# Neighbourhood attention: the swapped query operand is made on chip instead of stored and loaded a second time through DRAM

A Trainium2 kernel in raw Bass, reviewed for correctness before it was run.

## The reference

~~~python
import jax, jax.numpy as jnp
from jax import lax
import numpy as np
D_MODEL = 1024
BATCH = 1
SEQ = 1024
DEPTH = 2
GRID_W = 64
CTX_LEN = 256
N_MIXERS = 3
Q_BLOCK = 128
ROPE_THETA = 10000.0
NORM_EPS = 1e-6
GQA_HEAD_DIM = 128
GQA_HEADS = D_MODEL // GQA_HEAD_DIM
GQA_KV_HEADS = GQA_HEADS // 4
GQA_GROUP = GQA_HEADS // GQA_KV_HEADS
GQA_WIDTH = GQA_HEADS * GQA_HEAD_DIM
GQA_KV_WIDTH = GQA_KV_HEADS * GQA_HEAD_DIM
GQA_PROJ = 2 * GQA_WIDTH + 2 * GQA_KV_WIDTH
NA_HEAD_DIM = 64
NA_HEADS = D_MODEL // NA_HEAD_DIM
NA_WIDTH = NA_HEADS * NA_HEAD_DIM
NA_KH = 8
NA_KW = 16
NA_PROJ = 4 * NA_WIDTH
MLA_HEADS = 8
MLA_Q_LORA = 512
MLA_KV_LORA = 256
MLA_NOPE = 128
MLA_ROPE = 64
MLA_V = 128
MLA_WIDTH = MLA_HEADS * MLA_V
MLA_PROJ = MLA_Q_LORA + MLA_KV_LORA + MLA_ROPE + MLA_WIDTH
kernel_name = 'hybrid_gqa_natten_mla_prefix_dit'
def rms_norm(x, g):
    xf = x.astype(jnp.float32)
    y = xf * lax.rsqrt(jnp.mean(xf * xf, axis=-1, keepdims=True) + NORM_EPS)
    return (y * g.astype(jnp.float32)).astype(x.dtype)
def axial_rope_tables(n_tok, rot_dim):
    n_freq = rot_dim // 4
    inv = ROPE_THETA ** (-jnp.arange(n_freq, dtype=jnp.float32) / n_freq)
    t = jnp.arange(n_tok)
    row = (t // GRID_W).astype(jnp.float32)
    col = (t % GRID_W).astype(jnp.float32)
    ang_r = row[:, None] * inv
    ang_c = col[:, None] * inv
    ang = jnp.concatenate([ang_r, ang_r, ang_c, ang_c], axis=-1)
    return jnp.cos(ang), jnp.sin(ang)
def apply_axial_rope(x, cos, sin):
    n_freq = x.shape[-1] // 4
    bshape = (cos.shape[0],) + (1,) * (x.ndim - 3) + (cos.shape[1],)
    xs = x.reshape(x.shape[:-1] + (2, 2, n_freq))
    rot = jnp.concatenate([-xs[..., 1:2, :], xs[..., 0:1, :]], axis=-2).reshape(x.shape)
    return x * cos.reshape(bshape).astype(x.dtype) + rot * sin.reshape(bshape).astype(x.dtype)
def blocked_attention(q, k, v, scale):
    b, n_q = q.shape[:2]
    nb = n_q // Q_BLOCK
    qb = jnp.moveaxis(q.reshape((b, nb, Q_BLOCK) + q.shape[2:]), 1, 0)
    def one_block(q_blk):
        s = jnp.einsum('bqkgd,bnkd->bkgqn', q_blk, k, preferred_element_type=jnp.float32) * scale
        p = jax.nn.softmax(s, axis=-1).astype(v.dtype)
        return jnp.einsum('bkgqn,bnkd->bqkgd', p, v)
    o = lax.map(one_block, qb)
    return jnp.moveaxis(o, 0, 1).reshape((b, n_q) + o.shape[3:])
def gqa_axial_mixer(h_lat, h_ctx, w_in, q_g, k_g, w_out, cos, sin, need_ctx):
    def project(h):
        b, n = h.shape[:2]
        q, k, v, g = jnp.split(h @ w_in, [GQA_WIDTH, GQA_WIDTH + GQA_KV_WIDTH, GQA_WIDTH + 2 * GQA_KV_WIDTH], axis=-1)
        q = rms_norm(q.reshape(b, n, GQA_KV_HEADS, GQA_GROUP, GQA_HEAD_DIM), q_g)
        k = rms_norm(k.reshape(b, n, GQA_KV_HEADS, GQA_HEAD_DIM), k_g)
        v = v.reshape(b, n, GQA_KV_HEADS, GQA_HEAD_DIM)
        return q, k, v, g
    q_l, k_l, v_l, g_l = project(h_lat)
    q_c, k_c, v_c, g_c = project(h_ctx)
    q_l = apply_axial_rope(q_l, cos, sin)
    k_l = apply_axial_rope(k_l, cos, sin)
    scale = GQA_HEAD_DIM ** -0.5
    o_l = blocked_attention(q_l, jnp.concatenate([k_c, k_l], axis=1), jnp.concatenate([v_c, v_l], axis=1), scale)
    y_l = (o_l.reshape(h_lat.shape[:2] + (GQA_WIDTH,)) * jax.nn.silu(g_l)) @ w_out
    if not need_ctx:
        return y_l, None
    o_c = blocked_attention(q_c, k_c, v_c, scale)
    y_c = (o_c.reshape(h_ctx.shape[:2] + (GQA_WIDTH,)) * jax.nn.silu(g_c)) @ w_out
    return y_l, y_c
def neighbourhood_mixer(h_lat, h_ctx, w_in, rpb, w_out, need_ctx):
    b, n = h_lat.shape[:2]
    rows = n // GRID_W
    kh = min(NA_KH, rows)
    kw = NA_KW
    def project(h):
        q, k, v, g = jnp.split(h @ w_in, [NA_WIDTH, 2 * NA_WIDTH, 3 * NA_WIDTH], axis=-1)
        sh = h.shape[:2] + (NA_HEADS, NA_HEAD_DIM)
        return q.reshape(sh), k.reshape(sh), v.reshape(sh), g
    q_l, k_l, v_l, g_l = project(h_lat)
    q_c, k_c, v_c, g_c = project(h_ctx)
    grid = (b, rows, GRID_W, NA_HEADS, NA_HEAD_DIM)
    qg, kg, vg = q_l.reshape(grid), k_l.reshape(grid), v_l.reshape(grid)
    scale = NA_HEAD_DIM ** -0.5
    row_start = jnp.clip(jnp.arange(rows) - kh // 2, 0, rows - kh)
    col_idx = jnp.clip(jnp.arange(GRID_W) - kw // 2, 0, GRID_W - kw)[:, None] + jnp.arange(kw)
    col_off = col_idx - jnp.arange(GRID_W)[:, None] + (NA_KW - 1)
    def row_block(r):
        rs = row_start[r]
        q_r = lax.dynamic_index_in_dim(qg, r, axis=1, keepdims=False)
        k_win = lax.dynamic_slice_in_dim(kg, rs, kh, axis=1)[:, :, col_idx]
        v_win = lax.dynamic_slice_in_dim(vg, rs, kh, axis=1)[:, :, col_idx]
        row_off = rs + jnp.arange(kh) - r + (NA_KH - 1)
        bias = rpb[:, row_off[None, :, None], col_off[:, None, :]]
        s_loc = jnp.einsum('bqhd,biqjhd->bhqij', q_r, k_win, preferred_element_type=jnp.float32) * scale + bias
        s_ctx = jnp.einsum('bqhd,bchd->bhqc', q_r, k_c, preferred_element_type=jnp.float32) * scale
        s = jnp.concatenate([s_loc.reshape(b, NA_HEADS, GRID_W, kh * kw), s_ctx], axis=-1)
        p = jax.nn.softmax(s, axis=-1).astype(v_l.dtype)
        p_loc = p[..., :kh * kw].reshape(b, NA_HEADS, GRID_W, kh, kw)
        p_ctx = p[..., kh * kw:]
        return jnp.einsum('bhqij,biqjhd->bqhd', p_loc, v_win) + jnp.einsum('bhqc,bchd->bqhd', p_ctx, v_c)
    o = lax.map(row_block, jnp.arange(rows))
    o = jnp.moveaxis(o, 0, 1).reshape(b, n, NA_WIDTH)
    y_l = (o * jax.nn.silu(g_l)) @ w_out
    if not need_ctx:
        return y_l, None
    o_c = blocked_attention(q_c[:, :, :, None, :], k_c, v_c, scale)
    y_c = (o_c.reshape(h_ctx.shape[:2] + (NA_WIDTH,)) * jax.nn.silu(g_c)) @ w_out
    return y_l, y_c
def mla_mixer(h_lat, h_ctx, w_in, q_g, kv_g, w_uq, w_ukv, w_out, cos, sin, need_ctx):
    def project(h, use_rope):
        b, n = h.shape[:2]
        c_q, c_kv, k_r, g = jnp.split(h @ w_in, [MLA_Q_LORA, MLA_Q_LORA + MLA_KV_LORA, MLA_Q_LORA + MLA_KV_LORA + MLA_ROPE], axis=-1)
        q = (rms_norm(c_q, q_g) @ w_uq).reshape(b, n, MLA_HEADS, MLA_NOPE + MLA_ROPE)
        kv = (rms_norm(c_kv, kv_g) @ w_ukv).reshape(b, n, MLA_HEADS, MLA_NOPE + MLA_V)
        q_nope, q_rope = q[..., :MLA_NOPE], q[..., MLA_NOPE:]
        k_nope, v = kv[..., :MLA_NOPE], kv[..., MLA_NOPE:]
        k_r = k_r[:, :, None, :]
        if use_rope:
            q_rope = apply_axial_rope(q_rope, cos, sin)
            k_r = apply_axial_rope(k_r, cos, sin)
        q = jnp.concatenate([q_nope, q_rope], axis=-1)
        k = jnp.concatenate([k_nope, jnp.broadcast_to(k_r, (b, n, MLA_HEADS, MLA_ROPE))], axis=-1)
        return q, k, v, g
    q_l, k_l, v_l, g_l = project(h_lat, True)
    q_c, k_c, v_c, g_c = project(h_ctx, False)
    scale = (MLA_NOPE + MLA_ROPE) ** -0.5
    o_l = blocked_attention(q_l[:, :, :, None, :], jnp.concatenate([k_c, k_l], axis=1), jnp.concatenate([v_c, v_l], axis=1), scale)
    y_l = (o_l.reshape(h_lat.shape[:2] + (MLA_WIDTH,)) * jax.nn.silu(g_l)) @ w_out
    if not need_ctx:
        return y_l, None
    o_c = blocked_attention(q_c[:, :, :, None, :], k_c, v_c, scale)
    y_c = (o_c.reshape(h_ctx.shape[:2] + (MLA_WIDTH,)) * jax.nn.silu(g_c)) @ w_out
    return y_l, y_c
def setup_inputs(seed: int = 0) -> dict:
    key = jax.random.key(seed)
    ks = jax.random.split(key, 24)
    f32 = jnp.float32
    D = D_MODEL
    n_a = len(range(0, DEPTH, N_MIXERS))
    n_b = len(range(1, DEPTH, N_MIXERS))
    n_c = len(range(2, DEPTH, N_MIXERS))
    def dense(k, shape):
        return jax.random.normal(k, shape, f32) * shape[-2] ** -0.5
    def gain(k, shape):
        return 1.0 + 0.05 * jax.random.normal(k, shape, f32)
    return {
        'x': jax.random.normal(ks[0], (BATCH, SEQ, D), f32),
        'c': jax.random.normal(ks[1], (BATCH, D), f32),
        'ctx': jax.random.normal(ks[2], (BATCH, CTX_LEN, D), f32),
        'c_ctx': jax.random.normal(ks[3], (D,), f32),
        'mod_w': 0.5 * dense(ks[4], (DEPTH, D, 3 * D)),
        'mod_b': 0.01 * jax.random.normal(ks[5], (DEPTH, 3 * D), f32),
        'norm_g': gain(ks[6], (DEPTH, D)),
        'final_g': gain(ks[7], (D,)),
        'ga_w_in': dense(ks[8], (n_a, D, GQA_PROJ)),
        'ga_q_g': gain(ks[9], (n_a, GQA_HEAD_DIM)),
        'ga_k_g': gain(ks[10], (n_a, GQA_HEAD_DIM)),
        'ga_w_out': dense(ks[11], (n_a, GQA_WIDTH, D)),
        'na_w_in': dense(ks[12], (n_b, D, NA_PROJ)),
        'na_rpb': 0.1 * jax.random.normal(ks[13], (n_b, NA_HEADS, 2 * NA_KH - 1, 2 * NA_KW - 1), f32),
        'na_w_out': dense(ks[14], (n_b, NA_WIDTH, D)),
        'mla_w_in': dense(ks[15], (n_c, D, MLA_PROJ)),
        'mla_q_g': gain(ks[16], (n_c, MLA_Q_LORA)),
        'mla_kv_g': gain(ks[17], (n_c, MLA_KV_LORA)),
        'mla_w_uq': dense(ks[18], (n_c, MLA_Q_LORA, MLA_HEADS * (MLA_NOPE + MLA_ROPE))),
        'mla_w_ukv': dense(ks[19], (n_c, MLA_KV_LORA, MLA_HEADS * (MLA_NOPE + MLA_V))),
        'mla_w_out': dense(ks[20], (n_c, MLA_WIDTH, D)),
    }
def reference(x, c, ctx, c_ctx, mod_w, mod_b, norm_g, final_g,
              ga_w_in, ga_q_g, ga_k_g, ga_w_out,
              na_w_in, na_rpb, na_w_out,
              mla_w_in, mla_q_g, mla_kv_g, mla_w_uq, mla_w_ukv, mla_w_out):
    n_lat = x.shape[1]
    cos_a, sin_a = axial_rope_tables(n_lat, GQA_HEAD_DIM)
    cos_m, sin_m = axial_rope_tables(n_lat, MLA_ROPE)
    xc = ctx
    for i in range(DEPTH):
        kind, j = i % N_MIXERS, i // N_MIXERS
        need_ctx = i < DEPTH - 1
        shift, scale, gate = jnp.split(jax.nn.silu(c) @ mod_w[i] + mod_b[i], 3, axis=-1)
        shift_c, scale_c, gate_c = jnp.split(jax.nn.silu(c_ctx) @ mod_w[i] + mod_b[i], 3, axis=-1)
        h = rms_norm(x, norm_g[i]) * (1.0 + scale[:, None]) + shift[:, None]
        hc = rms_norm(xc, norm_g[i]) * (1.0 + scale_c) + shift_c
        if kind == 0:
            y, yc = gqa_axial_mixer(h, hc, ga_w_in[j], ga_q_g[j], ga_k_g[j], ga_w_out[j], cos_a, sin_a, need_ctx)
        elif kind == 1:
            y, yc = neighbourhood_mixer(h, hc, na_w_in[j], na_rpb[j], na_w_out[j], need_ctx)
        else:
            y, yc = mla_mixer(h, hc, mla_w_in[j], mla_q_g[j], mla_kv_g[j], mla_w_uq[j], mla_w_ukv[j], mla_w_out[j], cos_m, sin_m, need_ctx)
        x = x + gate[:, None] * y
        if need_ctx:
            xc = xc + gate_c * yc
    return rms_norm(x, final_g)
_drawn_inputs = setup_inputs
def setup_inputs(seed=0):
    import zlib
    import numpy as np
    out = dict(_drawn_inputs(seed))
    spreads = {}
    factors = {'ctx': 3.382, 'mod_b': 8.0, 'norm_g': 8.0, 'ga_q_g': 8.0, 'ga_k_g': 8.0, 'na_rpb': 8.0}
    for name, (base, spread) in spreads.items():
        noise = np.random.default_rng([zlib.crc32(name.encode()), seed]).standard_normal(out[name].shape)
        drawn = base * np.exp(spread * noise) if base else spread * noise
        out[name] = __import__('jax').numpy.asarray(drawn.astype(out[name].dtype))
    for name, factor in factors.items():
        out[name] = (out[name] * factor).astype(out[name].dtype)
    return out
~~~

## The kernel before

This version passed the check below.

Parts that the change does not touch are left out, as marked.

~~~python
from contextlib import ExitStack, contextmanager
import numpy as np
import concourse.bass as bass
from concourse import mybir
ALU = mybir.AluOpType
ACT = mybir.ActivationFunctionType
F32 = mybir.dt.float32
F32R = mybir.dt.float32r
AX = mybir.AxisListType.X
P = 128
D = 1024
KT = D // P
NCTX, NLAT = 256, 1024
T = NCTX + NLAT
TT = T // P
CT = NCTX // P
GRID_W = 64
EPS = 1e-6
THETA = 10000.0
HD = 128
QH, KVH = 8, 2
GROUP = QH // KVH
NH, ND = 16, 64
KH, KW = 8, 16
ROWS = NLAT // GRID_W
MASKED = -1e30
BIAS_ROWS, BIAS_W = 2 * KH - 1, 2 * GRID_W - 1
STRIPS, HALVES = 4, 2
STRIP_W, KEY_W = GRID_W // STRIPS, 2 * KW
STRIP_KEYS = ROWS * KEY_W
KEY_ROWS = 12
LOCAL = KEY_ROWS * KEY_W
NKEYS = LOCAL + NCTX
KINDS = 3
KIND = (0, 1, 1, 2)
FIRST_COL = (0, 8, 24, 32)
PAIRS = NH // 2
UNITS = STRIPS * PAIRS
STEPS = 4 * UNITS
ALL_CHUNKS = [(0, NCTX), (NCTX, 512), (NCTX + 512, 512)]
LAT_CHUNKS = [(NCTX, 512), (NCTX + 512, 512)]
# ... lines 42 to 55 left out
AREA_H = (0, 80)
AREA_X = (80, 120)
AREA_MID = (120, 160)
AREA_W = (160, 199)
AREA_QKV = (80, 160)
AREA_SCRATCH = (120, 140)
AREA_TABLES = (184, 200)
AREA_STAGE = (184, 199)
AREA_CONST = (203.5, 207)
class Core:
    BASE = 17 * 1024
# ... lines 67 to 79 left out
    def ps(self, name, shape):
        return self.stack.enter_context(self.nc.psum_tensor(name, shape, F32))
    def sem(self, name):
        self.sems.append(self.nc.alloc_semaphore(name=name))
        return self.sems[-1]
    @contextmanager
    def block(self):
# ... lines 87 to 93 left out
        for sem in old:
            self.nc.release_semaphore(sem)
# ... lines 96 to 110 left out
class NormSteps:
    PARTS = [(0, NCTX, 1), (NCTX, NLAT, 0)]
# ... lines 113 to 143 left out
    def scale(self, dve, k):
        rb = self.rb.rearrange("p a n -> p (a n)")
        for j, (a, n, s) in enumerate(self.PARTS):
            if k >= 2:
                dve.wait_ge(self.los, 2 * (k - 2) + j + 1)
            dve.scalar_tensor_tensor(out=self.t_[:, k % 2, a:a + n], in0=self.xt[:, k, a:a + n],
                                     scalar=self.mod[:, self.l, 8 + k, s:s + 1],
                                     in1=rb[:, 512 * j:512 * j + n],
                                     op0=ALU.mult, op1=ALU.mult).then_inc(self.scaled, 1)
    def low(self, dve, k):
        for j, (a, n, s) in enumerate(self.PARTS):
            dve.wait_ge(self.his, 2 * k + j + 1)
# ... lines 156 to 174 left out
class SideVectors:
    def __init__(self, c, io, consts, tag, mod, cols, banks, rows, bufs, halves):
        self.io, self.consts, self.mod, self.cols, self.banks = io, consts, mod, cols, banks
        self.row, self.w, self.halves = rows, bufs, halves
# ... lines 179 to 199 left out
    def take_row(self, eng, u, copy):
        eng.wait_ge(self.mm, 2 * u + 2)
        if u >= len(self.row):
            eng.wait_ge(self.turned, u + 1 - len(self.row))
        copy(self.row[u % len(self.row)][:, :], self.banks[u % len(self.banks)][:, :]).then_inc(self.rows, 1)
    def turn(self, pe, u):
        pe.wait_ge(self.rows, u + 1)
        for m in range(4):
            last = pe.matmul(self.banks[u % len(self.banks)][:, 2 * m:2 * m + 2],
# ... lines 209 to 226 left out
def norm_and_first_projections(c, io, consts, xt, hi, lo, mod, cols, first, wbuf, qk, kd, khi, klo, vhi, vlo, inv, q_split, w):
# ... lines 228 to 230 left out
    NQK, N = QH + KVH, QH + KVH + KT
    G0, V0 = (QH + KVH + KVH) * HD, (QH + KVH) * HD
    RING = 6
    with c.scope(AREA_SCRATCH):
# ... lines 235 to 260 left out
        BESIDE = len(beside.halves)
# ... lines 262 to 268 left out
        GROUPS = (2, 0, 1)
# ... lines 270 to 287 left out
        with c.block() as block:
            @block.sync
            def _(sp):
# ... lines 291 to 306 left out
                def weights(pair):
# ... lines 308 to 311 left out
                    at = columns(2 * pair)
                    sp.dma_start(raw[:, :, :], w[:, at:at + 256].rearrange("(k p) n -> p k n", p=P)).then_inc(loaded, 16)
                def swap(m):
                    if m < QH:
                        sp.wait_ge(summed, m + 1)
# ... lines 317 to 455 left out
            def _(act):
# ... lines 457 to 494 left out
                for n in range(N):
# ... lines 496 to 502 left out
                    if n == NQK - 1:
                        act.wait_ge(summed, NQK)
                        act.copy(rows[0:64, :], sums[0:64, :]).then_inc(rows_out, 1)
                        act.copy(rows[64:96, 0:NCTX], sums[64:96, 0:NCTX]).then_inc(rows_out, 1)
                        act.wait_ge(turned, 1)
                        spots = rb[:, :].rearrange("p (b g) -> p b g", b=4)
# ... lines 509 to 528 left out
            def _(dve):
                def low(n):
                    half = slice((n % 2) * P, (n % 2 + 1) * P)
                    dve.wait_ge(w_hi, n - 1)
# ... lines 533 to 632 left out
BIAS_FILLS = sum(len(bias_gaps(f, r)) for f in range(HALVES) for r in range(8))
# ... lines 634 to 641 left out
def bias_space(sp, io, kind, spaced):
    shift = (0, -8, -16)[kind]
    for c in range(STRIP_W):
        k0 = (max(c - 8, 0), c, min(8 + c, 16))[kind]
        at = k0 + shift - c + GRID_W - 1
        sp.dma_start(io["bias_wide"][:, kind, c, :, k0:k0 + KW], io["bias"][:, :, at:at + KW]).then_inc(spaced, 16)
def bias_rows(sp, io, f, tabled):
    taps = io["bias_wide"].rearrange("h k c e w -> (h k) c (e w)")
# ... lines 650 to 654 left out
GQA_TILES = [(NCTX + P * j, T) for j in range(NLAT // P)] + [(P * j, NCTX) for j in range(CT)]
GQA_N = len(GQA_TILES)
GQA_GROUPS = GQA_N // 2
S_RING = 5
# ... lines 659 to 661 left out
CHUNKS_BEFORE = [sum(len(key_chunks(q)) for q in range(p)) for p in range(GQA_N + 1)]
CHUNKS = CHUNKS_BEFORE[-1]
# ... lines 664 to 680 left out
def grouped_attention(c, io, consts, qk, khi, klo, vhi, vlo, inv_qk, q_split, wa, w_out):
# ... lines 682 to 686 left out
    with c.scope(AREA_H, (170, 171)):
# ... lines 688 to 698 left out
        S, TB, O = c.ps("S", [P, S_RING, 512]), c.ps("TB", [P, 2, 512]), c.ps("O", [P, 512])
# ... lines 700 to 720 left out
        LAG = 3
        PRODUCT = 2 + LAG
        OUT = PRODUCT + 2
        TAIL = OUT - 1
# ... lines 725 to 729 left out
        with c.block() as block:
# ... lines 731 to 809 left out
            def _(dve):
# ... lines 811 to 821 left out
                def reciprocal(h, gr):
# ... lines 823 to 827 left out
                    dve.reciprocal(rec[:, q:q + 2], tot[:, q:q + 2]).then_inc(recd, 1)
                def low(h, p, k):
                    a, n = key_chunks(p)[k]
                    no = chunk_no(p, k)
# ... lines 832 to 943 left out
PSUM_BANKS = 8
PAIRS2 = [(kind, 2 * i) for i in range(KT // 2) for kind in "qg"] + [("k", 2 * i) for i in range(KT // 2)]
DIRECT = 2
NP2 = len(PAIRS2)
def pair_ops(j):
    if j < DIRECT:
        return ["A11", "A12", "A21", "A22"]
    return ["A11", "S1", "S2", "A12", "S3", "S4", "A22"] + (["A21"] if PAIRS2[j][0] == "k" else [])
OP0 = [sum(len(pair_ops(i)) for i in range(j)) for j in range(NP2 + 1)]
NOPS = OP0[NP2]
OP_OF = [(j, r, name) for j in range(NP2) for r, name in enumerate(pair_ops(j))]
SLOTS = 5
def pair_blocks(j):
    return [(0, 0), (0, 1), (1, 0), (1, 1)] if j < DIRECT else [(0, 0), (1, 1), (0, 1), (1, 0)]
def split_block(j, i, f):
    return 4 * sum(kind != "g" for kind, _ in PAIRS2[:j]) + pair_blocks(j).index((i, f))
def gate_block(j, i, f):
    return 4 * sum(kind == "g" for kind, _ in PAIRS2[:j]) + pair_blocks(j).index((i, f))
def item_of(j, i, f):
    before = sum(4 if kind == "k" else 2 for kind, _ in PAIRS2[:j])
    return before + (pair_blocks(j).index((i, f)) if PAIRS2[j][0] == "k" else i)
ITEM_DMAS = [{"q": 8, "k": 4, "g": 1}[kind] for kind, _ in PAIRS2 for _ in range(4 if kind == "k" else 2)]
def stored_by(item):
    return sum(16 * ITEM_DMAS[o] for o in range(item % 3, item, 3))
def combos_before(o):
    return sum(name[0] == "S" for _, _, name in OP_OF[:o])
def keys_before(j):
    return sum(kind == "k" for kind, _ in PAIRS2[:j])
def out_and_second_projections(c, io, consts, mod, qk, hi, lo, wa, w1, keys, bias0, w_out, w, w_out1):
    nc = c.nc
    ORDER = [*range(CT, TT), *range(CT)]
    N = TT
    wa_hi, wa_lo = wa
    w1_hi, w1_lo = w1
# ... lines 978 to 1025 left out
    with c.scope():
# ... lines 1027 to 1075 left out
        MOVING = {"A11": (part_of_h(hi, 0, 0), part_of_h(lo, 0, 0)), "A12": (part_of_h(hi, 1, 0), part_of_h(lo, 1, 0)),
                  "S4": (part_of_h(hi, 1, 1), part_of_h(lo, 1, 1)), "A22": (t4_hi, t4_lo), "S1": (t1_hi, t1_lo),
                  "S2": (t2_hi, t2_lo), "S3": (t3_hi, t3_lo)}
        BANK_RING = (0, 1, 3, 4, 5, 2)
# ... lines 1080 to 1087 left out
        VB = D // 256
        V_RING = (6, 7, 0, 1, 2, 3)
# ... lines 1090 to 1104 left out
        with c.block() as block:
            @block.sync
            def _(sp):
# ... lines 1108 to 1118 left out
                def first_weights():
                    sp.wait_ge(freed, 1)
                    for n in range(2):
                        half = slice(n * P, (n + 1) * P)
                        sp.dma_start(raws[0][:, :, half], w[:, half].rearrange("(k p) n -> p k n", p=P)).then_inc(first[n], 16)
                def spill():
                    sp.wait_ge(lod, N - CT)
                    for x, from_ in enumerate((hi, lo)):
                        sp.dma_start(io["b12"][x], part_of_h(from_, 0, 1).bitcast(F32)).then_inc(spilled, 16)
                def restore():
                    sp.wait_ge(mm2, OP0[NP2 - 1] + 5)
                    for x, to in enumerate((hi, lo)):
                        sp.dma_start(part_of_h(to, 0, 1).bitcast(F32), io["b12"][x]).then_inc(restored, 16)
                def weights(j):
# ... lines 1133 to 1136 left out
                    else:
                        sp.wait_ge(w2l, OP0[j - 1] - OP0[1])
                    at = columns(j)
                    sp.dma_start(raws[j % 2][:, :, :], w[:, at:at + 256].rearrange("(k p) n -> p k n", p=P)).then_inc(loaded[j % 2], 16)
                def v_weights(i):
                    if i == 0:
# ... lines 1143 to 1151 left out
                def store(j, i, f=None):
                    kind, m = PAIRS2[j][0], PAIRS2[j][1] + i
                    item = item_of(j, i, f or 0)
                    slot = item % 3
                    if kind == "g":
                        sp.wait_ge(outg, max(gate_block(j, i, x) for x in range(2)) + 1)
                        sp.dma_start(io["gl"][m, :, :], gstage[:, slot, 0:NLAT]).then_inc(stored[slot], 16)
                        return
                    if kind == "q":
                        sp.wait_ge(outl, max(split_block(j, i, x) for x in range(2)) + 1)
                    else:
                        sp.wait_ge(outl, split_block(j, i, f) + 1)
                    for low in range(2):
                        for a in range(2):
                            rows, other = slice(64 * low, 64 * low + 64), slice(64 * (1 - low), 64 * (1 - low) + 64)
                            from_ = stage[64 * a:64 * a + 64, slot, low * NLAT:low * NLAT + NLAT].bitcast(F32)
                            at = 2 * STRIP_KEYS + 256 * a if kind == "q" else STRIP_KEYS * a + 256 * f
                            from_ = from_.rearrange("p (s n) -> p s n", s=STRIPS)
                            sp.dma_start(io["kq"][m, :, rows, at:at + 256].rearrange("s p n -> p s n"), from_).then_inc(stored[slot], 16)
                            if kind == "q":
                                sp.dma_start(io["kq"][m, :, other, at + 512:at + 768].rearrange("s p n -> p s n"),
                                             from_).then_inc(stored[slot], 16)
                def store_ctx(j, i):
                    sp.wait_ge(ctl, 2 * keys_before(j) + i + 1)
                    for low in range(2):
                        for a in range(2):
                            sp.dma_start(io["kc"][PAIRS2[j][1] + i, 64 * low:64 * low + 64, a, :],
                                         cstage[64 * a:64 * a + 64, low, :].bitcast(F32)).then_inc(cst, 16)
                def v_store(u):
                    i, t = u // TT, u % TT
                    sp.wait_ge(vout, u + 1)
                    from_ = vstage[:, u % 3, :].bitcast(F32).rearrange("p (a n) -> p a n", a=2)
                    if t < CT:
                        sp.dma_start(io["vc"][2 * i:2 * i + 2, :, t, :].rearrange("a p n -> p a n"), from_).then_inc(vst[u % 3], 16)
                        return
                    for x in range(2):
                        row = 2 * (t - CT) + x
                        sp.dma_start(io["vd"][2 * i:2 * i + 2, row % 4, :, row // 4, :].rearrange("a c n -> c a n"),
                                     from_[GRID_W * x:GRID_W * x + GRID_W]).then_inc(vst[u % 3], 16)
                def last_weights(k):
                    if k == 0:
                        sp.wait_ge(mm2, NOPS)
                        for i in range(3):
                            sp.wait_ge(stored[i], stored_by(len(ITEM_DMAS) + (i - len(ITEM_DMAS)) % 3))
                        sp.wait_ge(cst, 64 * 2 * keys_before(NP2))
                    sp.dma_start(w1_raw[:, k, :], w_out1[k * P:(k + 1) * P, :]).then_inc(w1l[k], 16)
                def rest_of(j):
                    kind = PAIRS2[j][0]
                    if j < DIRECT:
                        store(j, 1)
# ... lines 1202 to 1220 left out
                for j in range(NP2):
# ... lines 1222 to 1227 left out
                    if j == NP2 - 1:
                        v_weights(0)
                    if PAIRS2[j][0] == "k":
                        store(j, 0, 0)
                        store_ctx(j, 0)
                restore()
                rest_of(NP2 - 1)
                v_weights(1)
                v_weights(2)
                def first_inputs():
                    sp.wait_ge(vmm, 3 * TT)
                    sp.wait_ge(vl, 4)
                    sp.wait_ge(w1g, KT)
                    sp.dma_start(keys[:, 0:NH * NCTX].rearrange("p (i a n) -> p i a n", i=PAIRS, a=2).bitcast(F32),
                                 io["kc"].rearrange("i p a n -> p i a n")).then_inc(early, 16)
                    sp.dma_start(keys[:, NH * NCTX:NH * NCTX + KQ].bitcast(F32), io["kq"][0, 0]).then_inc(early, 16)
                    sp.dma_start(bias0[:, :, NCTX:], io["bias_table"][0, KIND[0]]).then_inc(early, 16)
                for u in range(VB * TT):
                    v_store(u)
                    if u == TT:
                        v_weights(3)
                    if u == 3 * TT:
                        first_inputs()
                    if u % 2 == 1 and u // 2 < KT:
                        last_weights(u // 2)
                for i in range(3):
                    sp.wait_ge(vst[i], v_stored_by(VB * TT + (i - VB * TT) % 3))
                sp.wait_ge(early, 48)
            @block.tensor
            def _(pe):
                def gate_rows(s):
                    if s:
                        pe.wait_ge(gd, 1)
                    for k in range(KT):
                        last = pe.transpose(ps[:, 6 + k // 4, (k % 4) * P:(k % 4 + 1) * P],
                                            mod[:, 0, 16 + k, s:s + 1].broadcast_to([P, P]), consts["ident"][:, :])
                    last.then_inc(gt, 1)
                def turn(n):
                    pe.wait_ge(xnd, n + 1)
                    if n:
# ... lines 1268 to 1272 left out
                def step(n):
# ... lines 1274 to 1277 left out
                    for part in range(2):
                        for b in range(2):
                            cols = slice(512 * b, 512 * b + 512)
                            for k in range(4 * part, 4 * part + 4):
                                if n == 0 and part and b == 0:
# ... lines 1283 to 1389 left out
            def _(act):
# ... lines 1391 to 1431 left out
                def cast(o):
# ... lines 1433 to 1440 left out
                    else:
                        act.wait_ge(summed, combos_before(o) + 1)
                        from_ = wsum[:, o % SLOTS, :, :]
                    act.copy(whi[:, o % SLOTS, :, :], from_).then_inc(w2h, 1)
                def keep(j):
                    act.wait_ge(mm2, OP0[j] + 1)
# ... lines 1447 to 1449 left out
                def high(j, i, f):
                    kind = PAIRS2[j][0]
                    from_, slot = block_source(j, i, f), item_of(j, i, f) % 3
                    act.wait_ge(stored[slot], stored_by(item_of(j, i, f)))
                    if j < DIRECT:
                        act.wait_ge(mm2, OP0[j] + 2 * i + 2)
# ... lines 1456 to 1459 left out
                    if kind == "q":
                        act.activation(placed(stage[:, slot, 0:NLAT], f), strips(from_), ACT.Copy, scale=ND ** -0.5).then_inc(outh, 1)
                    elif kind == "g":
                        act.activation(placed(gstage[:, slot, 0:NLAT], f), strips(from_), ACT.Silu).then_inc(outg, 1)
                    else:
                        for s in range(STRIPS):
# ... lines 1466 to 1533 left out
            def _(dve):
# ... lines 1535 to 1552 left out
                def reciprocal(n):
                    dve.wait_ge(rtd, n + 1)
                    dve.reciprocal(inv[:, n:n + 1], root[:, n:n + 1]).then_inc(rcd, 1)
                def low(n):
                    dve.wait_ge(hid, n + 1)
                    dve.tensor_tensor(lo[:, :, tokens(n)], scaled[:, :, :], hi[:, :, tokens(n)], ALU.subtract).then_inc(lod, 1)
# ... lines 1559 to 1599 left out
                def w_low2(o):
# ... lines 1601 to 1606 left out
                    from_ = operand(j, name) if name[0] == "A" else wsum[:, o % SLOTS, :, :]
                    dve.tensor_tensor(wlo[:, o % SLOTS, :, :], from_, whi[:, o % SLOTS, :, :], ALU.subtract).then_inc(w2l, 1)
                def add16(j):
                    t = j - DIRECT
# ... lines 1611 to 1720 left out
            def _(pool):
# ... lines 1722 to 1726 left out
                def split(n):
# ... lines 1728 to 1730 left out
                    pool.wait_ge(first[n], 16)
                    pool.tensor_copy(to[0], from_).then_inc(firsth, 1)
                    pool.wait_ge(firsth, n + 1)
                    pool.tensor_tensor(to[1], from_, to[0], ALU.subtract).then_inc(firstl, 1)
                    pool.wait_ge(firstl, n + 1)
                def combine(o):
# ... lines 1737 to 1761 left out
                pool.wait_ge(g1d, 1)
                for k in range(KT):
                    pool.wait_ge(w1l[k], 16)
                    pool.tensor_tensor(w1_raw[:, k, :], w1_raw[:, k, :], gate1[:, :], ALU.mult).then_inc(w1g, 1)
                    pool.wait_ge(w1g, k + 1)
                    pool.tensor_copy(w1_hi[:, k, :], w1_raw[:, k, :]).then_inc(w1h, 1)
                    pool.wait_ge(w1h, k + 1)
                    pool.tensor_tensor(w1_lo[:, k, :], w1_raw[:, k, :], w1_hi[:, k, :], ALU.subtract).then_inc(w1d, 1)
                pool.memset(bias0[:, :, 0:NCTX], 0.0).then_inc(zeroed, 1)
                pool.wait_ge(zeroed, 1)
                pool.wait_ge(w1d, KT)
KQ = 2 * STRIP_KEYS + 4 * 256
def neighbourhood_and_out(c, io, consts, keys, bias0, w_hi, w_lo):
    nc = c.nc
    with c.scope((0, 80), (112, 134.5)):
        kc = keys[:, 0:NH * NCTX].rearrange("p (h n) -> p h n", h=NH)
        kq = keys[:, NH * NCTX:].rearrange("p (s n) -> p s n", s=2)
        with c.place((112, 134.5)):
            g = c.sb("gate_in1", [P, 3, 256])
            bias = [bias0, *(c.sb(f"bias_set{i}", [P, HALVES, NKEYS]) for i in (1, 2))]
            prob = c.sb("nprob", [P, 3, NKEYS])
            inv, o = (c.sb(f"n_{x}", [P, 256]) for x in ("inv", "o"))
        vs = c.sb("v_strip", [P, 2, 6, 256], F32R)
        pthi, ptlo = c.sb("npt_hi", [P, 2, 12, P], F32R), c.sb("npt_lo", [P, 2, 12, P], F32R)
        ohi, olo = c.sb("on_hi", [P, 2, PAIRS, 256], F32R), c.sb("on_lo", [P, 2, PAIRS, 256], F32R)
        half = consts["silu_pad"][:, :, :].rearrange("p k n -> p (k n)")
        x, work, gain = c.sb("x_strip", [P, D]), c.sb("x_work", [P, D]), c.sb("final_gain", [P, D])
        nm, sums, rec, ss, root, rinv = (consts["selector"][:, 8 * i:8 * i + 8] for i in range(6))
    with c.scope():
        S, TB = c.ps("nS", [P, 2, 512]), c.ps("nTB", [P, 2, 512])
        O, acc = c.ps("nO", [P, 2, 512]), c.ps("nacc", [P, 2, 512])
        gl, zero = c.sem("gain_in"), c.sem("bias_zeroed")
        qkl, vl = [c.sem(f"qk_in{i}") for i in range(2)], [c.sem(f"v_in{i}") for i in range(2)]
        bl = [c.sem(f"bias_in{i}") for i in range(3)]
        qkd, mxd, expd, recd, td, hid, lod = (c.sem(x_) for x_ in (
            "n_scores", "n_max", "n_exp", "n_recip", "n_turned", "n_pt_hi", "n_pt_lo"))
        pvd, halfd, invd, sumd, gid, od, ohd, old = (c.sem(x_) for x_ in (
            "n_pv", "n_half", "n_inv", "n_summed", "n_gate_inv", "n_gated", "n_o_hi", "n_o_lo"))
        om, xl, x2d, sqd, rtd, rcd, outd, st = (c.sem(x_) for x_ in (
            "l_mm", "x1_in", "x2_half", "x2_squared", "x2_rooted", "x2_recip", "x_out", "x_stored"))
        x_last, st_last = c.sem("x1_last_in"), [c.sem(f"x_last_stored{b}") for b in range(2)]
        LAG = 2
        PV = LAG + 3
        OUT = PV + 1
        O1 = 4
        TILES = STRIPS * HALVES
        SETS = 3
        def S_(a, n):
            return S[:, :, :].rearrange("p b n -> p (b n)")[:, a:a + n]
        def place(p):
            u = p // 4
            return u // PAIRS, u % PAIRS, (p // 2) % 2, p % 2, u % 2
        def key_pieces(p):
            _, i, a, f, slot = place(p)
            own = NH * NCTX + KQ * slot + STRIP_KEYS * a + P * f
            return [(512 - NCTX, NCTX, keys[:, NCTX * (2 * i + a):NCTX * (2 * i + a) + NCTX]),
                    (512, LOCAL, keys[:, own:own + LOCAL])]
        def turns(f, k):
            return [(0, 2, 8 + f), (2, 3, 3 * f)][k]
        def rows(a):
            return slice(64 * a, 64 * a + 64)
        def o_step(p):
            n = p - O1 - 32
            if not 0 <= n < 32 * STRIPS:
                return None
            return n // 16, (n // 8) % 2, n % 8
# ... lines 1828 to 1831 left out
        END = STEPS + 32 + O1 + 4
        with c.block() as block:
            @block.sync
            def _(sp):
                def bias_in(gr):
                    s, i, a, _, _ = place(2 * gr)
                    if gr >= SETS:
                        sp.wait_ge(mxd, 2 * (gr - SETS) + 2)
                    sp.dma_start(bias[gr % SETS][:, :, NCTX:], io["bias_table"][2 * i + a, KIND[s]]).then_inc(bl[gr % SETS], 16)
                def kq_in(u):
                    s, i, slot = u // PAIRS, u % PAIRS, u % 2
                    if u >= 2:
                        sp.wait_ge(qkd, 4 * (u - 2) + 4)
                    sp.dma_start(kq[:, slot, :].bitcast(F32), io["kq"][i, s]).then_inc(qkl[slot], 16)
                def vg_in(u):
                    s, i, slot = u // PAIRS, u % PAIRS, u % 2
                    if u >= 2:
                        sp.wait_ge(pvd, 2 * (u - 2) + 2)
                    for r in range(4):
                        sp.dma_start(vs[KEY_W * r:KEY_W * r + KEY_W, slot, 0:4, :].bitcast(F32),
                                     io["vd"][i, r, FIRST_COL[s]:FIRST_COL[s] + KEY_W]).then_inc(vl[slot], 16)
                    sp.dma_start(vs[:, slot, 4:6, :].bitcast(F32), io["vc"][i]).then_inc(vl[slot], 16)
                    if u >= 3:
                        sp.wait_ge(gid, 2 * (u - 3) + 2)
                    sp.dma_start(g[:, u % 3, :], io["gl"][i, :, s * 256:s * 256 + 256]).then_inc(vl[slot], 16)
                sp.sem_inc(qkl[0], 16)
                sp.sem_inc(bl[0], 16)
                bias_in(1)
                for u in range(UNITS):
                    if u + 1 < UNITS:
                        kq_in(u + 1)
                        bias_in(2 * u + 2)
                    vg_in(u)
                    if u + 1 < UNITS:
                        bias_in(2 * u + 3)
                    if u == PAIRS + 2:
                        sp.dma_start(gain[:, :], io["final_g"].rearrange("(a d) -> a d", a=1).broadcast_to([P, D])).then_inc(gl, 16)
            @block.tensor
            def _(pe):
                def scores(p):
                    s, i, a, f, slot = place(p)
                    if p % 4 == 0 and p:
                        pe.wait_ge(qkl[slot], 16 * (p // 8 + 1))
                    if p:
                        pe.wait_ge(mxd, p)
                    at = 2 * STRIP_KEYS + 256 * a + f * P
                    q1, q2 = kq[:, slot, at:at + P], kq[:, slot, at + 512:at + 512 + P]
                    for at, n, moving in key_pieces(p):
                        pe.matmul(S_(at, n), q1, moving, start=True, stop=False)
                        last = pe.matmul(S_(at, n), q2, moving, start=False, stop=True)
                    last.then_inc(qkd, 1)
                def turn(p, k):
                    _, _, _, f, _ = place(p)
                    b0, n, _ = turns(f, k)
                    if k == 0:
                        pe.wait_ge(expd, p + 1)
# ... lines 1888 to 1893 left out
                def product(gr, second):
                    _, _, a, _, slot = place(2 * gr)
                    hi, lo = (t[:, gr % 2, :, :].rearrange("p j q -> p (j q)") for t in (pthi, ptlo))
                    to = O[:, gr % 2, 0:256]
                    if not second:
# ... lines 1899 to 1902 left out
                        for r in range(2):
                            at = (2 * gr + r) % 8
                            pe.transpose(O[:, gr % 2, 256 + r * P:256 + (r + 1) * P],
                                         rec[:, at:at + 1].broadcast_to([P, P]), consts["ident"][:, :])
                        pe.wait_ge(lod, 4 * gr + 4)
                        if gr % 2 == 0:
                            pe.wait_ge(vl[slot], 96 * (gr // 4 + 1))
                    work_ = [[(4, 4, 0, 256), (5, 5, 0, 256), (1, 1, 0, 256)],
                             [(2, 2, 0, 256), (0, 0, 0, P), (3, 3, P, P)]][second]
                    for n, (j, v, at, width) in enumerate(work_):
                        stat = vs[:, slot, v, a * P:(a + 1) * P]
                        first, final = not second and n == 0, second and n == 2
                        pe.matmul(to[:, at:at + width], stat, hi[:, 256 * j + at:256 * j + at + width], start=first, stop=False)
                        last = pe.matmul(to[:, at:at + width], stat, lo[:, 256 * j + at:256 * j + at + width], start=False, stop=final)
                    if second:
                        last.then_inc(pvd, 1)
                def out_project(tile, b, k):
                    s, f = tile // 2, tile % 2
                    if f == 0 and b == 0:
                        pe.wait_ge(old, PAIRS * s + k + 1)
                    if k == 0 and tile:
                        pe.wait_ge(x2d, 2 * (tile - 1) + b + 1)
# ... lines 1925 to 1943 left out
            def _(act):
# ... lines 1945 to 1957 left out
                def fold(gr):
                    _, _, a, _, _ = place(2 * gr)
                    act.wait_ge(pvd, gr + 1)
                    if gr >= 2:
                        act.wait_ge(od, gr - 1)
                    act.copy(inv[rows(a), :], O[rows(a), gr % 2, 256:512]).then_inc(invd, 1)
                    act.copy(half[rows(a), :], O[rows(1 - a), gr % 2, 0:256]).then_inc(halfd, 1)
                def norm(tile):
                    act.wait_ge(x2d, 2 * tile + 2)
# ... lines 1967 to 2010 left out
            def _(dve):
# ... lines 2012 to 2025 left out
                def reciprocal(p):
                    dve.wait_ge(expd, p + 1)
                    dve.reciprocal(rec[:, p % 8:p % 8 + 1], sums[:, p % 8:p % 8 + 1]).then_inc(recd, 1)
                def low(p, k):
                    _, _, _, f, _ = place(p)
                    _, n, j = turns(f, k)
# ... lines 2032 to 2035 left out
                def unite(gr):
                    _, _, a, _, _ = place(2 * gr)
                    dve.wait_ge(halfd, gr + 1)
                    dve.tensor_tensor(half[rows(a), :], O[rows(a), gr % 2, 0:256], half[rows(a), :], ALU.add).then_inc(sumd, 1)
                def residual(tile, b):
                    dve.wait_ge(om, 16 * tile + 8 * b + 8)
                    cols = slice(512 * b, 512 * b + 512)
                    if tile < TILES - 1:
                        dve.wait_ge(xl, 16 * (tile + 1))
# ... lines 2045 to 2048 left out
                def finish(tile):
# ... lines 2050 to 2052 left out
                    for b in range(2):
                        cols = slice(512 * b, 512 * b + 512)
                        dve.scalar_tensor_tensor(out=work[:, cols], in0=x_of(tile)[:, cols], scalar=rinv[:, tile:tile + 1],
                                                 in1=gain[:, cols], op0=ALU.mult, op1=ALU.mult).then_inc(outd, 1)
                for p in range(END):
# ... lines 2058 to 2062 left out
                    if 0 <= q < STEPS:
                        low(q, 0)
                        low(q, 1)
                    if 0 <= p - 1 < STEPS:
                        reciprocal(p - 1)
                    done = o_step(p - 1)
                    if done and done[2] == PAIRS - 1:
                        residual(done[0], done[1])
                    done = o_step(p - 3)
                    if done and done[1] == 1 and done[2] == PAIRS - 1:
                        if done[0] == 0:
                            dve.wait_ge(gl, 16)
                        finish(done[0])
            @block.gpsimd
            def _(pool):
                for i in range(1, SETS):
                    pool.memset(bias[i][:, :, 0:NCTX], 0.0).then_inc(zero, 1)
                for gr in range(STEPS // 2):
                    s, i, a, _, slot = place(2 * gr)
                    pool.wait_ge(invd, gr + 1)
                    if a == 0:
                        pool.wait_ge(vl[slot], 96 * (gr // 4 + 1))
                    if gr >= 2:
                        pool.wait_ge(od, gr - 1)
                    pool.tensor_tensor(inv[rows(a), :], inv[rows(a), :], g[rows(a), gr // 2 % 3, :], ALU.mult).then_inc(gid, 1)
                    pool.wait_ge(gid, gr + 1)
                    pool.wait_ge(sumd, gr + 1)
                    if a == 0 and gr >= 2:
                        pool.wait_ge(old, gr // 2)
                    pool.tensor_tensor(o[rows(a), :], half[rows(a), :], inv[rows(a), :], ALU.mult).then_inc(od, 1)
                    if a == 1:
                        u = gr // 2
# ... lines 2095 to 2102 left out
def backbone(nc, io, stop=None):
    with ExitStack() as stack:
        c = Core(nc, stack)
        with c.scope(AREA_CONST):
            consts = {"ident": c.sb("ident", [P, P]), "ones": c.sb("ones", [P, 1]), "eps": c.sb("eps", [P, 1]),
                      "silu_cols": c.sb("silu_cols", [P, 16]), "silu_pad": c.sb("silu_pad", [P, KT, 32]),
                      "lane_sum": c.sb("lane_sum", [P, 2]), "selector": c.sb("selector", [P, 63])}
            mod, cols = c.sb("mod", [P, 2, 24, 2]), c.sb("cols", [P, 66])
            inv = c.sb("qk_inv", [P, QH + KVH, TT])
        def scratch(name, shape):
            return nc.dram_tensor(name, shape, F32).ap()
        io["x1"] = scratch("x1_scratch", [NLAT, D])
        io["bias_wide"] = scratch("bias_wide_scratch", [NH, KINDS, STRIP_W, BIAS_ROWS, KEY_W])
        io["bias_table"] = scratch("bias_scratch", [NH, KINDS, P, HALVES, LOCAL])
        io["gd"] = scratch("gate_scratch", [KT, P, T])
        io["kq"] = scratch("kq_scratch", [PAIRS, STRIPS, P, 2 * STRIP_KEYS + 4 * 256])
        io["kc"] = scratch("k_ctx_scratch", [PAIRS, P, 2, NCTX])
        io["vd"] = scratch("v_scratch", [PAIRS, 4, GRID_W, 4, 4 * ND])
        io["vc"] = scratch("v_ctx_scratch", [PAIRS, P, CT, 4 * ND])
        io["gl"] = scratch("gate1_scratch", [KT, P, NLAT])
        io["b12"] = scratch("b12_scratch", [2, P, 4, 512])
        with c.scope(AREA_H):
            hi, lo = c.sb("h_hi", [P, KT, T], F32R), c.sb("h_lo", [P, KT, T], F32R)
        with c.scope(AREA_X):
            xt = c.sb("xt", [P, KT, T])
        with c.scope(AREA_QKV):
            qk = c.sb("q_rows", [P, QH, T])
            vhi, vlo = c.sb("v_hi0", [P, TT, 256], F32R), c.sb("v_lo0", [P, TT, 256], F32R)
# ... lines 2131 to 2141 left out
        with c.scope((80, 112)):
            keys = c.sb("keys", [P, NH * NCTX + 2 * KQ], F32R)
        with c.scope((134.5, 139.5)):
            bias0 = c.sb("bias_set0", [P, HALVES, NKEYS])
        ga, na, ga_out, na_out = io["ga_w_in"], io["na_w_in"], io["ga_w_out"], io["na_w_out"]
        steps = [
            lambda: norm_and_first_projections(c, io, consts, xt, hi, lo, mod, cols, FirstWeights(c, "q0", ga, 0, wbuf),
                                               wbuf, qk, kd, khi, klo, vhi, vlo, inv, q_split, ga),
            lambda: grouped_attention(c, io, consts, qk, khi, klo, vhi, vlo, inv, q_split, wa, ga_out),
            lambda: out_and_second_projections(c, io, consts, mod, qk, hi, lo, wa, w1, keys, bias0, ga_out, na, na_out),
            lambda: neighbourhood_and_out(c, io, consts, keys, bias0, *w1),
        ]
        for step in steps[:stop]:
            step()
_INS = ['x', 'c', 'ctx', 'c_ctx', 'mod_w', 'mod_b', 'norm_g', 'final_g', 'ga_w_in', 'ga_q_g', 'ga_k_g', 'ga_w_out',
        'na_w_in', 'na_w_out']
def kernel(**inputs):
# ... lines 2159 to 2170 left out
    for name, a in arrays.items():
# ... lines 2172 to 2174 left out
        io[name] = nc.dram_tensor(f"in_{name}", a.shape, _mybir.dt.from_np(a.dtype), kind="ExternalInput").ap()
    io["out"] = nc.dram_tensor("out", (1, NLAT, D), F32, kind="ExternalOutput").ap()
# ... lines 2177 to 2180 left out
~~~

## The change

The second score matmul of the neighbourhood stage needs the query's high and low halves on exchanged partitions. The earlier version wrote both arrangements to the `kq` scratch and loaded both for every unit. The new version stores one arrangement. The Pool engine builds the exchanged half in SBUF one or two units ahead, and two small DMAs prepare it for unit 0 before the stage begins. This cuts store and load traffic while the matmuls see the same operands.

~~~diff
--- before.py
+++ after.py
@@ -961,9 +961,9 @@
     return 4 * sum(kind == "g" for kind, _ in PAIRS2[:j]) + pair_blocks(j).index((i, f))
 def item_of(j, i, f):
     before = sum(4 if kind == "k" else 2 for kind, _ in PAIRS2[:j])
     return before + (pair_blocks(j).index((i, f)) if PAIRS2[j][0] == "k" else i)
-ITEM_DMAS = [{"q": 8, "k": 4, "g": 1}[kind] for kind, _ in PAIRS2 for _ in range(4 if kind == "k" else 2)]
+ITEM_DMAS = [{"q": 4, "k": 4, "g": 1}[kind] for kind, _ in PAIRS2 for _ in range(4 if kind == "k" else 2)]
 def stored_by(item):
     return sum(16 * ITEM_DMAS[o] for o in range(item % 3, item, 3))
 def combos_before(o):
     return sum(name[0] == "S" for _, _, name in OP_OF[:o])
@@ -1162,16 +1162,13 @@
                     else:
                         sp.wait_ge(outl, split_block(j, i, f) + 1)
                     for low in range(2):
                         for a in range(2):
-                            rows, other = slice(64 * low, 64 * low + 64), slice(64 * (1 - low), 64 * (1 - low) + 64)
+                            rows = slice(64 * low, 64 * low + 64)
                             from_ = stage[64 * a:64 * a + 64, slot, low * NLAT:low * NLAT + NLAT].bitcast(F32)
                             at = 2 * STRIP_KEYS + 256 * a if kind == "q" else STRIP_KEYS * a + 256 * f
                             from_ = from_.rearrange("p (s n) -> p s n", s=STRIPS)
                             sp.dma_start(io["kq"][m, :, rows, at:at + 256].rearrange("s p n -> p s n"), from_).then_inc(stored[slot], 16)
-                            if kind == "q":
-                                sp.dma_start(io["kq"][m, :, other, at + 512:at + 768].rearrange("s p n -> p s n"),
-                                             from_).then_inc(stored[slot], 16)
                 def store_ctx(j, i):
                     sp.wait_ge(ctl, 2 * keys_before(j) + i + 1)
                     for low in range(2):
                         for a in range(2):
@@ -1239,9 +1236,12 @@
                     sp.wait_ge(vl, 4)
                     sp.wait_ge(w1g, KT)
                     sp.dma_start(keys[:, 0:NH * NCTX].rearrange("p (i a n) -> p i a n", i=PAIRS, a=2).bitcast(F32),
                                  io["kc"].rearrange("i p a n -> p i a n")).then_inc(early, 16)
-                    sp.dma_start(keys[:, NH * NCTX:NH * NCTX + KQ].bitcast(F32), io["kq"][0, 0]).then_inc(early, 16)
+                    sp.dma_start(keys[:, NH * NCTX:NH * NCTX + KQ_IN].bitcast(F32), io["kq"][0, 0]).then_inc(early, 16)
+                    for x in range(2):
+                        sp.dma_start(keys[64 * x:64 * x + 64, NH * NCTX + KQ_IN:NH * NCTX + KQ].bitcast(F32),
+                                     io["kq"][0, 0, 64 - 64 * x:128 - 64 * x, 2 * STRIP_KEYS:]).then_inc(early, 16)
                     sp.dma_start(bias0[:, :, NCTX:], io["bias_table"][0, KIND[0]]).then_inc(early, 16)
                 for u in range(VB * TT):
                     v_store(u)
                     if u == TT:
@@ -1251,9 +1251,9 @@
                     if u % 2 == 1 and u // 2 < KT:
                         last_weights(u // 2)
                 for i in range(3):
                     sp.wait_ge(vst[i], v_stored_by(VB * TT + (i - VB * TT) % 3))
-                sp.wait_ge(early, 48)
+                sp.wait_ge(early, 80)
             @block.tensor
             def _(pe):
                 def gate_rows(s):
                     if s:
@@ -1770,8 +1770,9 @@
                 pool.memset(bias0[:, :, 0:NCTX], 0.0).then_inc(zeroed, 1)
                 pool.wait_ge(zeroed, 1)
                 pool.wait_ge(w1d, KT)
 KQ = 2 * STRIP_KEYS + 4 * 256
+KQ_IN = 2 * STRIP_KEYS + 2 * 256
 def neighbourhood_and_out(c, io, consts, keys, bias0, w_hi, w_lo):
     nc = c.nc
     with c.scope((0, 80), (112, 134.5)):
         kc = keys[:, 0:NH * NCTX].rearrange("p (h n) -> p h n", h=NH)
@@ -1789,8 +1790,9 @@
         nm, sums, rec, ss, root, rinv = (consts["selector"][:, 8 * i:8 * i + 8] for i in range(6))
     with c.scope():
         S, TB = c.ps("nS", [P, 2, 512]), c.ps("nTB", [P, 2, 512])
         O, acc = c.ps("nO", [P, 2, 512]), c.ps("nacc", [P, 2, 512])
+        turnd = c.sem("q_swapped")
         gl, zero = c.sem("gain_in"), c.sem("bias_zeroed")
         qkl, vl = [c.sem(f"qk_in{i}") for i in range(2)], [c.sem(f"v_in{i}") for i in range(2)]
         bl = [c.sem(f"bias_in{i}") for i in range(3)]
         qkd, mxd, expd, recd, td, hid, lod = (c.sem(x_) for x_ in (
@@ -1841,9 +1843,9 @@
                 def kq_in(u):
                     s, i, slot = u // PAIRS, u % PAIRS, u % 2
                     if u >= 2:
                         sp.wait_ge(qkd, 4 * (u - 2) + 4)
-                    sp.dma_start(kq[:, slot, :].bitcast(F32), io["kq"][i, s]).then_inc(qkl[slot], 16)
+                    sp.dma_start(kq[:, slot, 0:KQ_IN].bitcast(F32), io["kq"][i, s]).then_inc(qkl[slot], 16)
                 def vg_in(u):
                     s, i, slot = u // PAIRS, u % PAIRS, u % 2
                     if u >= 2:
                         sp.wait_ge(pvd, 2 * (u - 2) + 2)
@@ -1871,8 +1873,9 @@
                 def scores(p):
                     s, i, a, f, slot = place(p)
                     if p % 4 == 0 and p:
                         pe.wait_ge(qkl[slot], 16 * (p // 8 + 1))
+                        pe.wait_ge(turnd, 2 * (p // 4))
                     if p:
                         pe.wait_ge(mxd, p)
                     at = 2 * STRIP_KEYS + 256 * a + f * P
                     q1, q2 = kq[:, slot, at:at + P], kq[:, slot, at + 512:at + 512 + P]
@@ -2076,10 +2079,21 @@
             @block.gpsimd
             def _(pool):
                 for i in range(1, SETS):
                     pool.memset(bias[i][:, :, 0:NCTX], 0.0).then_inc(zero, 1)
+                def swap(u):
+                    if u >= UNITS:
+                        return
+                    slot = u % 2
+                    pool.wait_ge(qkl[slot], 16 * (u // 2 + 1))
+                    for x in range(2):
+                        pool.tensor_copy(kq[64 * x:64 * x + 64, slot, KQ_IN:],
+                                         kq[64 - 64 * x:128 - 64 * x, slot, 2 * STRIP_KEYS:KQ_IN]).then_inc(turnd, 1)
+                swap(1)
                 for gr in range(STEPS // 2):
                     s, i, a, _, slot = place(2 * gr)
+                    if a == 0:
+                        swap(gr // 2 + 2)
                     pool.wait_ge(invd, gr + 1)
                     if a == 0:
                         pool.wait_ge(vl[slot], 96 * (gr // 4 + 1))
                     if gr >= 2:
@@ -2114,9 +2128,9 @@
         io["x1"] = scratch("x1_scratch", [NLAT, D])
         io["bias_wide"] = scratch("bias_wide_scratch", [NH, KINDS, STRIP_W, BIAS_ROWS, KEY_W])
         io["bias_table"] = scratch("bias_scratch", [NH, KINDS, P, HALVES, LOCAL])
         io["gd"] = scratch("gate_scratch", [KT, P, T])
-        io["kq"] = scratch("kq_scratch", [PAIRS, STRIPS, P, 2 * STRIP_KEYS + 4 * 256])
+        io["kq"] = scratch("kq_scratch", [PAIRS, STRIPS, P, KQ_IN])
         io["kc"] = scratch("k_ctx_scratch", [PAIRS, P, 2, NCTX])
         io["vd"] = scratch("v_scratch", [PAIRS, 4, GRID_W, 4, 4 * ND])
         io["vc"] = scratch("v_ctx_scratch", [PAIRS, P, CT, 4 * ND])
         io["gl"] = scratch("gate1_scratch", [KT, P, NLAT])
~~~

## The check

The check is the build for the chip, then a run in the instruction-level simulator with its race detector on. The run must end, and the outputs must be finite and agree with the reference within bounds. The ways it can end:

A. it passes
B. a data race: two accesses to the same memory (SBUF, PSUM or DRAM) that nothing orders, a PSUM bank conflict among them
C. a semaphore race: a wait that different increments can meet, or an increment or clear that is not ordered with a wait and can change what the wait sees
D. deadlock or hang: instructions wait on each other for ever, whether the build finds the cycle, the simulator stops, or the run times out
E. NaN or inf turns up in an output or on the way
F. wrong values: finite, but they differ from the reference by more than the check allows
G. a read of memory that was never written or still holds another tile's data, or an access out of bounds
H. the build refuses the kernel: no space, an operand or instruction that the hardware rules do not allow, or a check of the builder such as low-precision accumulation
I. the chip stops the program with an error

## The review, before the run

**Layout.** `STRIP_KEYS` is 512, so `KQ_IN` is 1536 and `KQ` stays 2048. The second operand starts at `at + 512 = KQ_IN + 256*a + f*P`, and `swap` fills `KQ_IN:` (512 columns) from `2 * STRIP_KEYS:KQ_IN` (512 columns). For x=0, rows 0–63 come from rows 64–127, and x=1 is the reverse. This is the arrangement the removed `other` store produced. The narrower scratch is fully written: keys cover 0–1023 and queries 1024–1535. The SBUF slot stride remains `KQ`, so `key_pieces` is unaffected.

**Store counts.** A query item now issues 2×2 = 4 DMAs and `ITEM_DMAS` says 4. `stored_by` is derived from it, in `high` and in `last_weights` alike. `last_weights(0)` runs at u=1 and waits for all stores, so the reads of `io["kq"]` in `first_inputs` at u=30 come after them.

**Early loads.** There are five DMAs on `early`: context keys, `kq`, two swaps and bias. That is 80, and the wait is 80. The destinations are disjoint and stay inside the region the old load wrote.

**`turnd` counts.** Units 1..31 each add 2, in Pool order. `scores` for unit u waits `2 * (p // 4)` = 2u, so every swap up to u is complete. Unit 0 waits for none and has the early copy. `swap` returns for u ≥ 32.

**`qkl` as seen by Pool.** The wait is `16 * (u // 2 + 1)`. Slot 0 gets 16 from `sem_inc`, then 32 for unit 2; slot 1 gets 16 for unit 1. The next load on that semaphore needs PE to finish unit u, which needs the swap, so the count cannot run past an unexecuted wait.

**Reuse of a slot.** `swap(u)` overwrites the q2 area read by unit u-2. Pool has waited on a load that sp issued only after `qkd` reached `4 * (u - 2) + 4`. The load of unit u+2 overwrites what `swap(u)` reads. It waits for unit u's scores, which waited on `turnd`. Both hazards are ordered. The two copies of one swap touch disjoint bytes.

**Deadlock, the least trusted place.** Pool is in order, and `swap(u+2)` sits at the head of gr=2u.
- It needs `kq_in(u+2)`, hence scores through p=4u+3. Before that load sp needs `gid` 2u-4, `pvd` 2u-2 and `mxd` 4u+2. None of these needs Pool's gr=2u work.
- In the other direction, `scores(4u+8)` needs Pool to have finished gr=2u-1, so `fold(2u-1)` and `unite(2u-1)` must have run.
- With `PV = 5` and `OUT = 6`, that product falls at about PE step 4u+2 or 4u+3, and the fold and unite a step or two later, before 4u+8. A lag of ten steps (2gr+10) on ACT or DVE would close a cycle.
- The exact loop placement of `fold` and `unite` is not shown, so a little doubt remains.
- At the start, `swap(1)` needs the first load only, and `swap(2)` needs scores 0–3, which wait on nothing from Pool's loop.
- `out_project` at p=32s+43 needs the last unit of strip s. Pool reaches it after a swap that needs scores only through 32s+31.

**Operand rules.** Pool copies 64 partitions from start 64 to start 0 and back, with one SBUF input and no PSUM. ACT already shifts partitions the same way in `fold`. The Trainium skill's GPSIMD Engine Reference discusses Pool instructions that read partitions another core wrote and asks for a semaphore. Here the source was written by DMA and is waited for.

**Dtype and numerics.** Source and destination are both F32R, and Pool already reads and writes F32R in `w1_hi`/`w1_lo`. The values were already rounded, so the copy changes nothing.

**Uninitialised reads.** The slot 1 q2 area is first written by `swap(1)` and first read by `scores(4)`, after `turnd` ≥ 2.

**Names and semaphores.** `KQ_IN` is a module global resolved at call time. One more semaphore is needed.

Chances: A 0.89, B 0.02, C 0.01, D 0.04, E 0.005, F 0.01, G 0.005, H 0.015, I 0.005.

Forecast: A

## The result

The version failed with a data race.

~~~text
RaceCondition: Serialization hazard (Pool instruction with Q7 core 4 writing SBUF partitions 64-79 then Pool instruction with Q7 core 0 writing SBUF partitions 64-79): the earlier instruction is Pool instruction #189 and engine Pool is only synchronized with Pool instructions through #187 when the current instruction issues; two Q7 cores both reading, or both writing, the same 16 SBUF partitions at the same time can corrupt data and hang the Pool engine (seen on trn2 hardware). Make the Pool engine wait for the earlier instruction's completion before it issues the current one.
Earlier instruction:
I-20652 :  PL Memset out=[dt.float32@bias_set2_14170_set:[[1280, 128], [640, 2], [1, 256]]] mode=Const constant=0  update:S[bias_zeroed]++1
Current instruction:
I-20655 :  PL TensorCopy out=[dt.float32r@keys_77_set+531968:[[8192, 64], [1, 512]]] in=[dt.float32r@keys_77_set+7168:[[8192, 64], [1, 512]]]  update:S[q_swapped]++1
~~~

## The repair

A later version passed the same check. Against the failing version:

~~~diff
--- before.py
+++ after.py
@@ -2082,22 +2082,26 @@
                     pool.memset(bias[i][:, :, 0:NCTX], 0.0).then_inc(zero, 1)
                 def swap(u):
                     if u >= UNITS:
                         return
                     slot = u % 2
                     pool.wait_ge(qkl[slot], 16 * (u // 2 + 1))
                     for x in range(2):
                         pool.tensor_copy(kq[64 * x:64 * x + 64, slot, KQ_IN:],
                                          kq[64 - 64 * x:128 - 64 * x, slot, 2 * STRIP_KEYS:KQ_IN]).then_inc(turnd, 1)
+                        pool.wait_ge(turnd, 2 * (u - 1) + x + 1)
+                pool.wait_ge(zero, SETS - 1)
                 swap(1)
                 for gr in range(STEPS // 2):
                     s, i, a, _, slot = place(2 * gr)
                     if a == 0:
+                        if gr:
+                            pool.wait_ge(old, gr // 2)
                         swap(gr // 2 + 2)
                     pool.wait_ge(invd, gr + 1)
                     if a == 0:
                         pool.wait_ge(vl[slot], 96 * (gr // 4 + 1))
                     if gr >= 2:
                         pool.wait_ge(od, gr - 1)
                     pool.tensor_tensor(inv[rows(a), :], inv[rows(a), :], g[rows(a), gr // 2 % 3, :], ALU.mult).then_inc(gid, 1)
                     pool.wait_ge(gid, gr + 1)
                     pool.wait_ge(sumd, gr + 1)
~~~

## Which parts matter

Each of these was run through the same check:

- only the part of the repair at lines 2091 to 2091 (from `swap(1)`) of the failing version: failed with a data race ("RaceCondition: Serialization hazard (Pool instruction with Q7 core 4 reading SBUF partitions 64-79 then Pool instruction with Q7 core 0 reading SBUF partitions 64-79): the earlier instruction is Pool instruction #199 and engine Pool is only synchronized with Pool instructions through #198 when the current instruction issues; two Q7 cores both reading, or both writing, the same 16 SBUF partitions at the same time can corrupt data and hang the Pool engine (seen on trn2 hardware). Make the Pool engine wait for the earlier instruction's completion before it ")
- only the part of the repair at lines 2095 to 2095 (from `swap(gr // 2 + 2)`) of the failing version: failed with a data race, as before

## Why

**The lines.** The Pool block begins with two memsets that each write all 128 partitions: `pool.memset(bias[i][:, :, 0:NCTX], 0.0).then_inc(zero, 1)` for i = 1 and 2. The new `swap(1)` follows. Its only wait is `pool.wait_ge(qkl[slot], 16 * (u // 2 + 1))`, which waits for a DMA. Pool never waits on `zero` before the copies.

**The current instruction.** A row of `keys` is 4096 + 2·2048 = 8192 elements. The output offset is 531968 = 64·8192 + 7680, and 7680 = 4096 + 2048 + 1536. That is partition 64, slot 1, column `KQ_IN`. The input offset is 7168 = 4096 + 2048 + 1024, so partition 0, slot 1, column `2 * STRIP_KEYS`. This is the x=1 copy of `swap(1)`, from partitions 0–63 to 64–127.

**Why it conflicts.** In the memset of `bias_set2`, core 4 writes partitions 64–79. In the shifted copy, core 0 writes partitions 64–79. The bytes differ (`bias_set2` against `keys`), but the rule in the message concerns two cores writing the same 16 partitions. Pool is synchronized only through #187 and the memset is #189, so both can be in flight.

The x=0 copy issued earlier without complaint. It writes partitions 0–63, and if core 0 takes its first 16 there, that is the core the memset uses for them. It reads 64–127, and a memset reads nothing.

**A second place.** With only the lines inserted at 2091, the memset hazard is gone and another appears: core 4 reading 64–79 in #199, then core 0 reading 64–79, with Pool synchronized through #198. Counting compute instructions from #189:
- `swap(1)` is #190–191 and `swap(2)` is #192–193.
- gr=0 and gr=1 take #194–197.
- #198–199 would fall in the left-out lines under `if a == 1:`.

The next instruction is then the x=0 copy of `swap(3)`, at the head of gr=2, whose input starts at partition 64. The current instruction of that run is not printed and waits are assumed not to be numbered, so this placement is inferred.

**The repair.**
- `pool.wait_ge(zero, SETS - 1)` waits for 2, that is, both memsets, before `swap(1)`. It answers the printed message directly.
- `if gr: pool.wait_ge(old, gr // 2)` holds each swap from `swap(3)` on until the previous unit's work has signalled `old`. The run without it shows that it is needed. The run with it alone still raced, so the 2091 part is needed too.
- `pool.wait_ge(turnd, 2 * (u - 1) + x + 1)` was inserted at the same place as the `zero` wait and not run apart from it. Waiting for the x=0 copy before issuing x=1 might by itself move the synchronized mark past #189. By the core mapping that fits the messages, the two copies of one swap do not put two cores on the same partitions for the same kind of access, so its own need is not shown.

These waits give the completion order that the message asks for, so they cure the hazard and do not hide it. The repair leaves the store, scratch-shape, `ITEM_DMAS` and `early` changes as they were in the failing version.

**Not settled.** It is not settled whether one wait of the 2091 part alone would suffice, or which. Nor is the exact rule by which a core is assigned when an operand starts at partition 64: both messages fit cores counted from the operand's first partition.

## On a chip

It could do harm, according to the checker's message, which says that two cores both reading or both writing the same 16 partitions can corrupt data and hang the Pool engine, "seen on trn2 hardware". The Trainium skill's GPSIMD Engine Reference confirms that consecutive Pool instructions are no barrier between the Q7 cores, though the harm it describes is a stale read. How often this kernel would be hit is not shown.

## The review in hindsight

The review reached the right topic and closed it too early: "Here the source was written by DMA and is waited for." It took the rule about Q7 cores to concern only a read of bytes that another core had written, and checked only the copy's source. It settled the pair of copies with "The two copies of one swap touch disjoint bytes". No conflict within that pair is shown, but a test by address was not carried further to the cores.

It did not ask which Pool instructions could still be running when the copy issues, or which core serves which partitions once a copy moves data by 64. The printed code shows what raises both questions. The two full-height memsets stand just before `swap(1)`, with no Pool wait on `zero` between, and `kq[64 * x:64 * x + 64, ...]` is filled from `kq[64 - 64 * x:128 - 64 * x, ...]`. The Pool instructions of this block that were printed before the change used equal partitions for input and output.

The both-writing rule itself is known only from the message, but the missing order was visible. Least trust went to a deadlock instead. The repaired version keeps that swap order, adds waits and ran to the end.

## What to carry to other kernels

When a change adds a Pool instruction whose output partitions differ from its input partitions, or that starts at another partition than Pool instructions near it, list every earlier Pool instruction that may still be in flight and compare cores per group of 16 partitions, not only byte addresses. Two Q7 cores both reading or both writing one group need a completion wait or an explicit drain between them, even when the tensors are unrelated, and so does a read of what another core has just written. A wait on a DMA's semaphore does not by itself give that order. Check every place where the helper is called: here the first call raced, and the repair without the wait in the loop raced as well.
